# A change to a kernel

A Trainium2 kernel in raw Bass. Each change is traced through the code before it is run; then its result is given, and at the end why.

## The inputs

From the reference program:

~~~python
D_MODEL = 1024
BATCH = 1
SEQ = 256
DEPTH = 2
GRID_W = 64
N_MIXERS = 2
NA_HEADS = 16
NA_HEAD_DIM = D_MODEL // NA_HEADS
NA_KH = 8
NA_KW = 16
DA_HEADS = 8
DA_HEAD_DIM = D_MODEL // (2 * DA_HEADS)
Q_BLOCK = 128
T5_BUCKETS = 32
T5_MAX_DIST = 128
D_FF = 2816
CONV_WIDTH = 3
PLE_DIM = 256
N_NORMS = 5
N_A_LAYERS = (DEPTH + 1) // 2
N_B_LAYERS = DEPTH // 2
EPS = 1e-6
DEPTH_2 = 1
HG_HEADS = 4
HG_KDIM = 128
HG_VDIM = 128
HG_FDIM = HG_HEADS * HG_KDIM
HG_WIDTH = HG_HEADS * HG_VDIM
CHUNK = 64
MLA_HEADS = 4
Q_LORA = 256
KV_LORA = 128
NOPE_DIM = 128
ROPE_DIM = 64
V_DIM = 128
QK_DIM = NOPE_DIM + ROPE_DIM
MLA_WIDTH = MLA_HEADS * V_DIM
QBLOCK = 128
ROPE_THETA = 10000.0
MIX_WIDTH = HG_WIDTH + MLA_WIDTH
IN_SIZES = (HG_FDIM, HG_FDIM, HG_WIDTH, HG_WIDTH, Q_LORA, KV_LORA, ROPE_DIM)
IN_WIDTH = sum(IN_SIZES)
_drawn_inputs = setup_inputs
def setup_inputs(seed=0):
    out = dict(first_inputs(seed))
    for name, value in second_inputs(seed + 1).items():
        if name != "x":
            out[name + "_2"] = value
    return out
def setup_inputs(seed=0):
    import zlib
    import numpy as np
    out = dict(_drawn_inputs(seed))
    spreads = {}
    factors = {'ffn_conv_b': 3.507,
     'ln_ffn1_2': 8.0,
     'ln_mix_2': 6.291,
     'hg_out_norm_2': 26.36,
     'q_a_norm_2': 8.0,
     'kv_a_norm_2': 24.4,
     'ln_ffn2_2': 27.742,
     'ln_ple_2': 64.0,
     'ln_final_2': 8.238,
     'p_2': 3.441,
     'w_ple_gate_2': 5.162,
     'w_ple_proj_2': 3.444}
    for name, (base, spread) in spreads.items():
        noise = np.random.default_rng([zlib.crc32(name.encode()), seed]).standard_normal(out[name].shape)
        drawn = base * np.exp(spread * noise) if base else spread * noise
        out[name] = __import__('jax').numpy.asarray(drawn.astype(out[name].dtype))
    for name, factor in factors.items():
        out[name] = (out[name] * factor).astype(out[name].dtype)
    return out
~~~

## The kernel

This version passes the check below. Parts that the changes do not touch are left out, as marked.

~~~python
from contextlib import ExitStack
import math
import numpy as np
import concourse.bass as bass
from concourse import mybir
ALU = mybir.AluOpType
ACT = mybir.ActivationFunctionType
F32 = mybir.dt.float32
F32R = mybir.dt.float32r
I32 = mybir.dt.int32
AX = mybir.AxisListType
P = 128
S = 256
T = S // P
D = 1024
KT = D // P
BANK = 512
# ... lines 18 to 23 left out
SLAB = 2048
RAW = 3
RING = 5
WORK = 4
NA_HEADS, NA_DIM = 16, 64
# ... lines 29 to 31 left out
BUCKET_LO = [0, 1, 2, 3, 4, 5, 6, 7, 8, 12, 16, 23, 32, 46, 64, 91, S]
HG_HEADS, HG_DIM = 4, 128
HGW = HG_HEADS * HG_DIM
MLA_HEADS, NOPE, ROPE, VD = 4, 128, 64, 128
QK = NOPE + ROPE
QLORA, KVLORA = 256, 128
# ... lines 38 to 44 stand in the diff
N_CONV = 3 * FT + FT
EARLY_UP = FT - 4
COLUMN_SLABS = {0: [0, 1, 4, 5, 8, 9, 10, 11], 3: [2, 3, 4, 5, 8, 9, 10, 11]}
VALUE_SLABS = {0: [2, 6], 3: [0, 6]}
BANK_ORDER = {0: "c0 c1 c2 c3 taps v0.0 v0.1 T0 c4 V0 T1 c5 V1 c6 c7 v1.0 v1.1 T2 V2 T3 c8 V3 c9 c10 o0 c11 c12 c13"
# ... lines 50 to 52 left out
def plan(w):
    slabs = []
    G = {}
    H = {}
    B = {}
# ... lines 58 to 60 left out
    E = {}
    cols = [0, 0]
    X = {}
    ACC = {}
    def stage(name, groups, steps=()):
        G[name] = count["g"]
# ... lines 67 to 74 left out
        H[name] = count["h"]
# ... lines 76 to 87 left out
        if PHASES[ph] in ("na", "da", "mix"):
# ... lines 89 to 98 left out
    def event(name, n, scale, squares, parts=1):
        E[name] = (len(ev), cols[0])
# ... lines 101 to 108 left out
    for ph, kind in enumerate(PHASES):
# ... lines 110 to 147 left out
        elif kind in ("ffn", "glu"):
# ... lines 149 to 234 left out
def two_blocks(nc, w, out):
    slabs, G, H, B, EV, E, X, ACC, FREE, n_cols = plan(w)
    n_slabs = len(slabs)
    ctx = ExitStack()
    with ctx:
        def sb(name, shape, dt=F32):
            return ctx.enter_context(nc.sbuf_tensor(name, shape, dt))
        def sem(name):
            return ctx.enter_context(nc.semaphore(name))
        acc = ctx.enter_context(nc.psum_tensor("acc", [P, 4, BANK], F32))
        work = ctx.enter_context(nc.psum_tensor("work", [P, WORK, BANK], F32))
        raw = sb("raw", [P, RAW, SLAB])
        w_hi = sb("w_hi", [P, RING, SLAB], F32R)
        w_lo = sb("w_lo", [P, RING, SLAB], F32R)
        x = sb("x", [P, T, D])
        xn = sb("xn", [P, T, D])
        pts7 = sb("pts7", [P, 2, BANK])
        hT_both = sb("hT_both", [P, KT, 2, S], F32R)
        hT_hi, hT_lo = hT_both[:, :, 0, :], hT_both[:, :, 1, :]
        aux_hi = sb("aux_hi", [P, 4, S], F32R)
        aux_lo = sb("aux_lo", [P, 4, S], F32R)
        gb = sb("gb", [P, D])
# ... lines 257 to 259 left out
        ident = sb("ident", [P, P])
# ... lines 261 to 265 left out
        rstd = sb("rstd", [P, n_cols])
# ... lines 267 to 279 left out
        def z(a, b, shape=None, parts=P):
            v = Z[0:parts, a:b]
            if shape is None:
                return v
            names = "abcd"[:len(shape)]
            return v.rearrange(f"p ({' '.join(names)}) -> p {' '.join(names)}",
                               **{n: s for n, s in zip(names[1:], shape[1:])})
        qT, kT, vtok = z(0, 2048, (KT, S)), z(2048, 4096, (KT, S)), z(4096, 6144, (T, D))
# ... lines 288 to 301 left out
        gate, A = z(6144, 7168, (T, HGW)), z(9728, 11264, (12, P))
# ... lines 303 to 305 left out
        vrow, crow, wrow = z(11480, 11608), z(11608, 11864, (2, P)), z(12248, 12376)
        lamr, lamp = z(11864, 12120, (2, 2, 64)), z(12120, 12248, (2, 64))
# ... lines 308 to 314 stand in the diff
        hi_done, lo_done = sem("hi_done"), sem("lo_done")
        used, down_done, acc_full = sem("slab_used"), sem("down_done"), sem("acc_full")
        gate_full, gate_read, gate_ready = sem("gate_full"), sem("gate_read"), sem("gate_ready")
        bank_full = [sem(f"bank_full{i}") for i in range(WORK)]
# ... lines 319 to 324 stand in the diff
        t5_loaded, eb_stored = sem("t5_loaded"), sem("eb_stored")
        bias_dma, consts_ready = sem("bias_dma"), sem("consts_ready")
        rpb_loaded, wmask_ready, table_ready = sem("rpb_loaded"), sem("wmask_ready"), sem("table_ready")
        gb_loaded = sem("gb_loaded")
        prow_loaded = sem("prow_loaded")
        sq_done, rstd_done = sem("sq_done"), sem("rstd_done")
        xn_ready, x_ready = sem("xn_ready"), sem("x_ready")
        part_hi, part_ready = sem("part_hi"), sem("part_ready")
        s_full, s_free, max_done = sem("s_full"), sem("s_free"), sem("max_done")
        exp_done, w_ready = sem("exp_done"), sem("w_ready")
        conv_done, act_done = sem("conv_done"), sem("act_done")
        hid_done = sem("hid_done")
        hid_hi_done, hid_ready, sig_done = sem("hid_hi_done"), sem("hid_ready"), sem("sig_done")
        rope_done = sem("rope_done")
        lb_loaded, lb_max, lb_exp = sem("lb_loaded"), sem("lb_max"), sem("lb_exp")
        f_sig, f_ready, lg_ready, kin_ready = sem("f_sig"), sem("f_ready"), sem("lg_ready"), sem("kin_ready")
        a_cleared = sem("a_cleared")
        dec_in, dec_done, qk_ready, mask_ready = sem("dec_in"), sem("dec_done"), sem("qk_ready"), sem("mask_ready")
        turn_full, x_quarter = sem("turn_full"), sem("x_quarter")
        scales_full, scales_ready = sem("scales_full"), sem("scales_ready")
        minus_ready = sem("minus_ready")
        out_scaled, out_half = sem("out_scaled"), sem("out_half")
        out_ready, stored = sem("out_ready"), sem("stored")
        dve_chain, pool_chain = sem("dve_chain"), sem("pool_chain")
        sems = {"used": used, "down": down_done, "acc": acc_full, "gate": gate_full}
        def full(eng, g):
            eng.wait_ge(bank_full[g % WORK], g // WORK + 1)
        def evacuated(eng, g):
            kind, n = FREE[g]
            if kind == "split":
                eng.wait_ge(part_ready, n)
            else:
                eng.wait_ge(bank_free[g % WORK], n)
        def open_bank(pe, g):
            if g >= WORK:
                evacuated(pe, g - WORK)
            return work[:, g % WORK, :]
# ... lines 362 to 381 left out
        def backwards(ap):
            step, n = ap.ap[-1]
            return bass.AP(ap.tensor, ap.offset + step * (n - 1), [*ap.ap[:-1], [-step, n]])
        def window2(ap):
            return bass.AP(ap.tensor, ap.offset, [ap.ap[0], [P, 2], [1, S]])
        def bank(g, a=None):
            v = work[:, g % WORK, :]
            return v if a is None else v.rearrange("p (a b) -> p a b", a=a)
# ... lines 390 to 396 stand in the diff
            return half[:, step // 2 * P:(step // 2 + 1) * P]
        def split_done(eng, ph, t, k):
            eng.wait_ge(part_ready, H[f"n{ph}.{t}"] - 8 + split_order(ph).index(k) + 1)
        def gains_of(ph, k):
# ... lines 401 to 432 left out
        def _(sp):
            for t in range(T):
                sp.dma_start(x[:, t, :], w["x"][0, t * P:(t + 1) * P, :]).then_inc(x_loaded[t], 16)
            for n, (src, k, c, _) in enumerate(slabs):
                if n == RAW:
                    early_rows(sp)
# ... lines 439 to 446 stand in the diff
                sp.dma_start(out[0, t * P:(t + 1) * P, half], xn[:, t, half]).then_inc(stored, 16)
            sp.wait_ge(stored, 16 * 2 * T)
        @block.gpsimd
        def _(pool):
# ... lines 451 to 464 left out
            def powers(name):
                while raised[0] <= names.index(name):
                    i, c = E[names[raised[0]]]
                    n, scale, squares, parts = EV[i]
                    if parts > 1:
                        for p in range(parts):
                            pool.wait_ge(sq_done, squares - parts + p + 1)
                            so_far = ms[:, c + p - 1:c + p] if p else EPS
                            if scale is None:
                                link(pool.tensor_scalar(ms[:, c + p:c + p + 1], ssq[:, c + p:c + p + 1],
                                                        so_far, None, ALU.add))
                            else:
                                link(pool.tensor_scalar(ms[:, c + p:c + p + 1], ssq[:, c + p:c + p + 1],
                                                        scale, so_far, ALU.mult, ALU.add))
                        pool.tensor_tensor(rstd[:, c:c + 1], ms[:, c + parts - 1:c + parts], mhalf[:, 0:1], ALU.pow)                            .then_inc(rstd_done, 1)
                    else:
                        pool.wait_ge(sq_done, squares)
                        link(pool.tensor_scalar(ms[:, c:c + n], ssq[:, c:c + n], scale, EPS, ALU.mult, ALU.add))
                        pool.tensor_tensor(rstd[:, c:c + n], ms[:, c:c + n], mhalf[:, 0:n], ALU.pow)\
                            .then_inc(rstd_done, 1)
                    raised[0] += 1
# ... lines 486 to 491 left out
            link(pool.memset(ident[:, :], 0.0))
# ... lines 493 to 506 stand in the diff
                select(v[:, 0:48], NEG, [(-55, [[1, 48]], 1, ALU.is_ge)], None)
# ... lines 508 to 521 left out
            for b in range(16):
                lo, hi = BUCKET_LO[b], BUCKET_LO[b + 1]
# ... lines 524 to 582 left out
        def _(act):
            fed = [0]
            def feed(upto):
                while fed[0] < min(upto, n_slabs):
                    n = fed[0]
                    act.wait_ge(landed[n % RAW], 16 * (n // RAW + 1))
                    if n >= RING:
                        released(act, n - RING)
                    size = slabs[n][1] * slabs[n][2]
                    act.activation(w_hi[:, n % RING, 0:size], raw[:, n % RAW, 0:size], ACT.Copy).then_inc(hi_done, 1)
                    fed[0] += 1
            def feed_half(i):
# ... lines 595 to 597 left out
                act.wait_ge(landed[n % RAW], 16 * (n // RAW + 1))
# ... lines 599 to 601 left out
                if i == 1:
                    ins.then_inc(hi_done, 1)
                    fed[0] += 1
            def square_sum(junk, v, col, scale=1.0):
                act.activation(junk, v, ACT.Square, scale=scale, accum_out=ssq[:, col:col + 1]).then_inc(sq_done, 1)
            def split(dst, src, scale=1.0):
                act.activation(dst, src, ACT.Copy, scale=scale).then_inc(part_hi, 1)
# ... lines 609 to 616 stand in the diff
                            full(act, G[f"n{ph}.{t}"] + i)
                        k = split_order(ph)[i]
                        split(hT_hi[:, k, t * P:(t + 1) * P], turned_block(ph, t, i), gains_of(ph, k))
            def pre(ph, t, qs=None):
                quarters = ph and PHASES[ph - 1] == "ple" and t == 1
                for q in range(3 if quarters else 2) if qs is None else qs:
                    if q == 1 and quarters:
                        act.wait_ge(x_quarter, ple_index(ph - 1) + 1)
                    elif ph:
                        act.wait_ge(x_ready, 4 * (ph - 1) + 2 * t + min(q, 1) + 1)
                    elif q == 0:
                        act.wait_ge(x_loaded[t], 16)
                    cs = slice(256 + q * 256, 512 + q * 256) if q and quarters else slice(q * 512, (q + 1) * 512)
                    square_sum((pp if ph == 10 else xn)[:, t, cs], x[:, t, cs], E[f"pre{ph}.{t}"][1] + q, 1.0 / 32)
            def post(ph, t, qs=range(2)):
                for q in qs:
                    if ph in ACC:
                        act.wait_ge(acc_full, ACC[ph] + 2 * t + q + 1)
# ... lines 635 to 641 stand in the diff
                    square_sum(junk[:, 2 * t + q, :], acc[:, 2 * t + q, :], E[f"post{ph}.{t}"][1] + q, scale)
            def gates(ph, n):
                i, c = E[f"pre{ph}.{n // 2 if n < 4 else 1}"]
                act.wait_ge(rstd_done, i + 1)
                act.wait_ge(acc_full, ACC[ph] + n + 1)
                dst, src = gate_piece(n)
                act.activation(dst, src, ACT.Sigmoid, scale=rstd[:, c:c + 1]).then_inc(sig_done, 1)
            def attention_end(ph):
# ... lines 650 to 659 left out
                pre(ph + 1, 1, (0,))
                tile_parts(ph + 1, 1, range(4))
                pre(ph + 1, 1, (1,))
                tile_parts(ph + 1, 1, range(4, 8))
            def table(func):
# ... lines 665 to 671 stand in the diff
                    return
                b = B[ph] + 1
                if ph == 2:
                    gates(2, 1)
                    pre(3, 0)
# ... lines 677 to 720 left out
            def evac(g, dst, src, func=ACT.Copy):
                full(act, g)
                act.activation(dst, src, func).then_inc(bank_free[g % WORK], 1)
# ... lines 724 to 731 left out
            def weights_turned(ph, u):
                if ph == 0:
                    if 0 < u < 7:
                        full(act, G[f"V0.{u - 1}"])
                    for j in range(2):
                        dst = pts[:, j, :] if u < 7 else sc[:, j, :]
# ... lines 738 to 743 left out
            def head_squares(ph, u):
                g, c = G[f"V{ph}.{u}"], E[f"o{ph}.{u // 4}"][1]
                full(act, g)
                for a in range(2):
                    col = c + 2 * (u % 4) + 1 - a
                    act.activation(bank(g)[:, S + a * P:S + (a + 1) * P], bank(g)[:, a * P:(a + 1) * P], ACT.Square,
                                   scale=rinv[:, u % 4, a:a + 1], accum_out=ssq[:, col:col + 1]).then_inc(sq_done, 1)
                o = xn[:, 1, u * P:(u + 1) * P]
                act.activation(bass.AP(o.tensor, o.offset, [o.ap[0], [-D, 2], [1, P]]), bank(g)[:, 0:S]
                               .rearrange("p (a b) -> p a b", a=2), ACT.Copy).then_inc(bank_free[g % WORK], 1)
            def output_parts(ph, q):
                hi = aux_hi if q == 0 else hT_hi
                for j in range(2):
                    for t in range(T):
# ... lines 758 to 760 left out
                        else:
                            act.wait_ge(part_ready, H[f"o{ph}.{q}"] - 3 + t)
                        split(hi[:, ks, tile], src, subg[:, 0:1] if ph == 3 else 1.0)
            def columns_out(ph, n):
                g, f = G[f"c{ph}.{n}"], n // 4 * 2 + n % 2
                if n // 2 % 2 == 0:
                    evac(g, backwards(qT[:, f, :].rearrange("p (t c) -> p t c", t=T)),
                         bank(g)[:, 0:S].rearrange("p (t c) -> p t c", t=T))
# ... lines 769 to 780 stand in the diff
                unit_exps(0, 1)
                weights_turned(0, 0)
# ... lines 783 to 819 stand in the diff
                unit_exps(0, 7)
                weights_turned(0, 6)
# ... lines 822 to 894 left out
            def ffn(ph, kind):
                b, c0, d0 = B[ph], B[f"tiles{ph}"], B[f"down{ph}"]
# ... lines 897 to 949 left out
            def gains(src, n):
                act.dma_start(gb[:, 0:n], bass.AP(src.tensor, src.offset, [[0, P], [1, n]])).then_inc(gb_loaded, 16)
            def mixer(b):
# ... lines 953 to 1022 left out
                for t in range(T):
                    full(act, G["hi"] + t)
                    act.activation(hv[:, t, :], bank(G["hi"] + t), ACT.Copy, scale=root(t))\
                        .then_inc(bank_free[(G["hi"] + t) % WORK], 1)
# ... lines 1027 to 1040 left out
                for t in range(T):
                    act.activation(gate[:, t, :], acc[:, t, :], ACT.Copy, scale=root(t)).then_inc(gate_read, 1)
# ... lines 1043 to 1055 left out
                for t in range(T):
                    full(act, G["ho"] + t)
                    for h in range(HG_HEADS):
                        square_sum(xn[:, t, h * P:(h + 1) * P], bank(G["ho"] + t)[:, h * P:(h + 1) * P],
                                   E[f"hg{t}"][1] + h)
                for t in range(T):
# ... lines 1062 to 1082 stand in the diff
            act.activation(lame[:, :], lamc[:, 0:2], ACT.Exp).then_inc(lam_exp, 1)
            for ph, kind in enumerate(PHASES):
                b = B[ph]
                if ph in (1, 2, 4, 5, 8):
                    gains({1: w["norm_g"][0, 3], 2: w["norm_g"][1, 1], 4: w["norm_g"][1, 3],
                           5: w["hg_out_norm_2"][0].rearrange("h c -> (h c)"), 8: w["ln_final_2"]}[ph], HGW if ph == 5 else D)
# ... lines 1089 to 1102 left out
            act.wait_ge(rstd_done, i + 1)
            act.wait_ge(out_scaled, 1)
            act.activation(xn[:, 1, 0:512], xn[:, 1, 0:512], ACT.Copy, scale=rstd[:, c:c + 1]).then_inc(out_half, 1)
# ... lines 1106 to 1108 left out
        def _(dve):
            links, fed = [0], [0]
# ... lines 1111 to 1114 left out
            def feed(upto):
                while fed[0] < min(upto, n_slabs):
                    n = fed[0]
                    dve.wait_ge(hi_done, n + 1)
                    size = slabs[n][1] * slabs[n][2]
                    dve.tensor_tensor(w_lo[:, n % RING, 0:size], raw[:, n % RAW, 0:size],
                                      w_hi[:, n % RING, 0:size].bitcast(F32), ALU.subtract).then_inc(lo_done, 1)
                    fed[0] += 1
            def feed_half(i):
                n = fed[0]
                half = slices(slabs[n][1] * slabs[n][2] // 2)[i]
                dve.wait_ge(hi_done, n + 1)
                ins = dve.tensor_tensor(w_lo[:, n % RING, half], raw[:, n % RAW, half],
                                        w_hi[:, n % RING, half].bitcast(F32), ALU.subtract)
                if i == 1:
                    ins.then_inc(lo_done, 1)
# ... lines 1131 to 1133 left out
            def split(lo, src, hi, n, gain=None):
# ... lines 1135 to 1140 left out
                ins.then_inc(part_ready, 1)
            def tile_parts(ph, t, steps=range(8)):
                if ph < 10:
                    for i in steps:
                        k, tile = split_order(ph)[i], slice(t * P, (t + 1) * P)
                        split(hT_lo[:, k, tile], turned_block(ph, t, i), hT_hi[:, k, tile],
                              H[f"n{ph}.{t}"] - 8 + i + 1, gains_of(ph, k))
            def normed(ph, t):
                if f"n{ph}.{t}" in X:
                    i, c = E[f"pre{ph}.{t}"]
                    dve.wait_ge(rstd_done, i + 1)
                    for q in range(2):
                        half = slice(q * 512, (q + 1) * 512)
                        dve.tensor_scalar(xn[:, t, half], x[:, t, half], rstd[:, c:c + 1], None, ALU.mult)\
                            .then_inc(xn_ready, 1)
            def post_scaled(ph, t, qs=range(2)):
                i, c = E[f"post{ph}.{t}"]
                i_gain = {0: 0, 1: 1, 3: 2, 4: 3}[ph]
                if t == 0:
                    dve.wait_ge(gb_loaded, 16 * (i_gain + 1))
# ... lines 1161 to 1167 stand in the diff
                                                       op0=ALU.mult, op1=ALU.mult)
                    else:
                        ins = dve.tensor_tensor(xn[:, t, half], acc[:, 2 * t + q, :], gb[:, half], ALU.mult)
                if 1 in qs:
                    link(ins)
            def post_added(ph, t):
                i, c = E[f"post{ph}.{t}"]
                dve.wait_ge(rstd_done, i + 1)
# ... lines 1176 to 1188 left out
            def add(t, q):
                dve.wait_ge(acc_full, ACC[7] + 2 * t + q + 1)
                xv = x[:, t, q * 512:(q + 1) * 512]
                dve.tensor_tensor(xv, acc[:, 2 * t + q, :], xv, ALU.add).then_inc(x_ready, 1)
# ... lines 1193 to 1207 left out
            def first_rows_out():
                i, c = E["pre10.0"]
                dve.wait_ge(rstd_done, i + 1)
# ... lines 1211 to 1283 left out
            def expand(u):
# ... lines 1285 to 1288 left out
                dst = bias[:, 2 * (u % 2):2 * (u % 2) + 2, :]
# ... lines 1290 to 1320 left out
            def output(u):
# ... lines 1322 to 1326 left out
                dve.tensor_tensor(bass.AP(o.tensor, o.offset, [o.ap[0], [-D, 2], [64, 2], [1, 64]]),
                                  bass.AP(v.tensor, v.offset, [v.ap[0], [64, 2], [P, 2], [1, 64]]),
                                  bass.AP(r.tensor, r.offset, [r.ap[0], [1, 2], [2, 2], [0, 64]]), ALU.mult)\
                    .then_inc(bank_free[g % WORK], 1)
            def scaled_outputs(ph, q):
                i, c = E[f"o{ph}.{q}"]
                dve.wait_ge(rstd_done, i + 3)
# ... lines 1334 to 1340 left out
            def output_parts(ph, q):
                hi, lo = (aux_hi, aux_lo) if q == 0 else (hT_hi, hT_lo)
                for j in range(2):
                    for t in range(T):
# ... lines 1345 to 1357 stand in the diff
                feed(b + 5)
# ... lines 1359 to 1368 stand in the diff
                feed(b + 10)
# ... lines 1370 to 1384 stand in the diff
                scores(0, 7)
                feed(b + 16)
# ... lines 1387 to 1457 left out
            def ffn(ph, kind):
                b, c0, d0 = B[ph], B[f"tiles{ph}"], B[f"down{ph}"]
# ... lines 1460 to 1464 left out
                for c in range(FT):
# ... lines 1466 to 1478 left out
                    else:
                        link(scaled)
                        dst = cbuf[:, c % 2, :]
# ... lines 1482 to 1542 left out
            def mixer(b):
# ... lines 1544 to 1664 left out
                def gated(t):
                    i, c = E[f"hg{t}"]
                    dve.wait_ge(rstd_done, i + 1)
                    g, v = G["ho"] + t, xn[:, t, 0:HGW]
                    dve.tensor_tensor(v.rearrange("p (h c) -> p h c", h=4), bank(g, 4),
                                      over(rstd[:, c:c + 4], P), ALU.mult).then_inc(bank_free[g % WORK], 1)
# ... lines 1671 to 1675 left out
                for t in range(T):
                    tile = slice(t * P, (t + 1) * P)
                    split(hT_lo[:, 0:4, tile], bank(G["om"] + t, 4), hT_hi[:, 0:4, tile], H["om"] - 1 + t)
# ... lines 1679 to 1685 stand in the diff
                link(dve.tensor_tensor(lamp, lamr[:, :, 0, :], lamr[:, :, 1, :], ALU.mult))
                dve.tensor_reduce(lamc[:, 0:2], lamp, AX.X, ALU.add).then_inc(lam_sum, 1)
            def rotary():
# ... lines 1689 to 1704 left out
                for c in (c1, c2, c3):
                    link(dve.scalar_tensor_tensor(out=rot, in0=turns, scalar=-c, in1=src, op0=ALU.mult, op1=ALU.add))
# ... lines 1707 to 1719 stand in the diff
                dve.tensor_scalar(lamc[:, 3:4], lamc[:, 2:3], LAMBDA_INIT, None, ALU.subtract)
                g = G["taps"]
                full(dve, g)
                dve.tensor_copy(convT[:, :, :], bank(g)[:, 0:2 * N_CONV].rearrange("p (l c) -> p l c", l=2))
                dve.tensor_copy(vecT[:, N_EARLY:N_VEC], bank(g)[:, 2 * N_CONV:2 * N_CONV + N_VEC - N_EARLY])
                dve.tensor_copy(vecT[:, KT:N_EARLY], bank(g)[:, 2 * N_CONV + N_VEC - N_EARLY + KT:2 * N_CONV + N_VEC])\
                    .then_inc(bank_free[g % WORK], 1)
                evacuated(dve, g)
                dve.tensor_scalar(subg[:, :], vecT[:, G_SUBLN:G_SUBLN + 1], 1.0 - LAMBDA_INIT, None, ALU.mult)
# ... lines 1729 to 1745 left out
            dve.wait_ge(rstd_done, i + 1)
            dve.wait_ge(out_scaled, 3)
            dve.tensor_scalar(xn[:, 1, 512:D], xn[:, 1, 512:D], rstd[:, c:c + 1], None, ALU.mult).then_inc(out_ready, 1)
        @block.tensor
        def _(pe):
# ... lines 1751 to 1754 left out
            def slab(n):
                pe.wait_ge(lo_done, n + 1)
                k, c = slabs[n][1:3]
                return [r[:, n % RING, 0:k * c].rearrange("p (k n) -> p k n", k=k) for r in (w_hi, w_lo)]
# ... lines 1759 to 1762 left out
            def cols(i, n=P):
                return slice(i * n, (i + 1) * n)
            def turn(g, blocks):
# ... lines 1766 to 1769 left out
                ins.then_inc(bank_full[g % WORK], 1)
            def columns(g, n):
# ... lines 1772 to 1776 left out
                ins.then_inc(bank_full[g % WORK], 1)
            def turn_x(ph, t):
                if ph == 10:
                    return
                if PHASES[ph] == "ple":
                    b = [open_bank(pe, G[f"n{ph}.{t}"] + i) for i in range(2)]
                    for k in range(KT):
                        if k % 4 == 0:
                            pe.wait_ge(x_ready, 4 * (ph - 1) + 2 * t + k // 4 + 1)
# ... lines 1786 to 1791 stand in the diff
                        whole = PHASES[ph - 1] == "ple" and t == 1
# ... lines 1793 to 1802 left out
                    ins.then_inc(turn_full, 1)
            def turn_scales(ph):
                for t in range(T):
                    i, c = E[f"pre{ph}.{t}"]
                    pe.wait_ge(rstd_done, i + 1)
                    ins = pe.transpose(acc[:, 0, cols(t)], over(rstd[:, c], P), ident[:, :])
                ins.then_inc(scales_full, 1)
            def keep_busy(n):
                for _ in range(n):
                    pe.matmul(work[:, WORK - 1, 0:P], ident[:, :], ident[:, :], start=True, stop=True)
            def turn_taps():
                pe.wait_ge(taps_loaded, 16 * 4)
                g = G["taps"]
                d = open_bank(pe, g)
                for l in range(2):
                    pe.transpose(d[:, l * N_CONV:(l + 1) * N_CONV], crow[0:N_CONV, l, :],
                                 ident[0:N_CONV, 0:N_CONV])
                n = N_VEC - N_EARLY
                pe.wait_ge(late_rows_loaded, 16 * 6)
                pe.transpose(d[:, 2 * N_CONV:2 * N_CONV + n], wrow[0:n, :], ident[0:n, 0:n])
                pe.wait_ge(rows_loaded, 16 * 6)
                ins = pe.transpose(d[:, 2 * N_CONV + n:2 * N_CONV + N_VEC], vrow[0:N_EARLY, :],
                                   ident[0:N_EARLY, 0:N_EARLY])
                ins.then_inc(bank_full[g % WORK], 1)
            def rows(g, n, width):
                for kh in range(2):
                    v = slab(n + kh)
                    for t in range(T):
# ... lines 1831 to 1834 left out
                        if kh == 1:
                            ins.then_inc(bank_full[(g + t) % WORK], 1)
                        elif t == 1:
                            ins.then_inc(used, 1)
            def value_rows(ph, half, kh, t):
# ... lines 1840 to 1846 left out
                if kh == 1:
                    ins.then_inc(bank_full[g % WORK], 1)
# ... lines 1849 to 1888 left out
            def half_columns(ph, n):
                v, g = slab(B[ph] + COLUMN_SLABS[ph][n // 2]), G[f"c{ph}.{n}"]
                b = open_bank(pe, g)
                for k in range(KT):
# ... lines 1893 to 1915 stand in the diff
                if u >= 2:
                    pe.wait_ge(s_free, units_before[ph] + u - 1)
                for a in range(2):
                    for j in range(2):
                        p = slice(j * 64, j * 64 + 64)
# ... lines 1921 to 1931 left out
            def unit_values(ph, u):
                g = G[f"V{ph}.{u}"]
                b = open_bank(pe, g)
                for j in range(2 if ph == 0 else 1):
                    evacuated(pe, G[f"T{ph}.{u}"] + j)
                    if ph == 0:
                        wt, n, c0 = (pts if u < 7 else sc)[:, j, :], NA_DIM, (2 * u + j) * NA_DIM
                    else:
                        wt, n, c0 = pts[:, u % 2, :], P, u * P
# ... lines 1941 to 1944 left out
                ins.then_inc(bank_full[g % WORK], 1)
# ... lines 1946 to 1952 left out
            def output_piece(ph, kh, t, half, ks=range(4)):
# ... lines 1954 to 1957 left out
                for k in ks:
                    if half == 0 and k % 2 == 0:
                        pe.wait_ge(part_ready, H[f"o{ph}.{kh}"] - 3 + k + t)
# ... lines 1961 to 1964 left out
                if kh == 1:
                    ins.then_inc(acc_full, 1)
# ... lines 1967 to 1977 stand in the diff
                value_rows(0, 0, 1, 0)
                unit_turn(0, 0)
                value_rows(0, 0, 1, 1)
                half_columns(0, 4)
# ... lines 1982 to 2092 left out
            def ffn(ph):
                b0, c0 = B[ph], B[f"tiles{ph}"]
# ... lines 2095 to 2172 left out
            def mixer(b):
# ... lines 2174 to 2189 left out
                    tile_rows(G["hi"] + t, b + 8, HGW, t, kh)
# ... lines 2191 to 2201 left out
                def scores(u):
                    p = slice(64 * (u % 2), 64 * (u % 2) + 64)
                    for a in range(2):
                        dst = acc[:, u, cols(a, S)]
# ... lines 2206 to 2345 left out
                ins.then_inc(bank_full[g % WORK], 1)
# ... lines 2347 to 2349 left out
                for t in range(T):
# ... lines 2351 to 2357 left out
                    ins.then_inc(bank_full[(G["ho"] + t) % WORK], 1)
# ... lines 2359 to 2364 left out
                for t in range(T):
                    pe.wait_ge(part_ready, H["om"] - 1 + t)
                    for half in range(2):
                        acc_piece(n + 2 + half, t, half, 0, False, True).then_inc(acc_full, 1)
# ... lines 2369 to 2385 stand in the diff
                elif kind in ("ffn", "glu"):
                    ffn(ph)
                elif kind == "mix":
# ... lines 2389 to 2411 left out
~~~

## The check

Each version is built for the chip and then run in the instruction-level simulator with its race detector on. The run must end, and the outputs must be finite and agree with the reference within bounds. A version can fail by a data race, a semaphore race, a deadlock, NaN or inf, wrong values, a read of memory that it has not written, or a refusal by the build. The simulator fills memory that was never written with NaN and refuses most reads of bytes that still belong to an earlier tile. The race detector takes semaphore waits and drains, with what follows from them, as order. Queue order serves between TensorE's matmuls and transposes, except in the row-tile case below; on another engine it does not order a compute instruction's write after an earlier compute instruction's read, whatever the distance. It also counts as data races, when nothing orders them, two engines on one PSUM bank and 32-partition quadrant, reads included; two matmuls from different row tiles of one tiling mode into one bank and quadrant; and two Pool instructions in which different Q7 cores both read or both write the same 16 partitions, the cores being counted from each operand's start partition. A wait on an engine's compute instruction covers its earlier compute instructions. Most reads of SBUF or PSUM bytes last written under another tensor's name are refused, padding included.

## Change 1, to the kernel above

~~~diff
--- before.py
+++ after.py
@@ -38,7 +38,8 @@
 CHUNK = 64
 LEVELS = [64, 32, 16, 8, 4, 2, 1, 0]
 PHASES = ["na", "ffn", "ple", "da", "ffn", "ple", "glu", "mix", "glu", "ple"]
-UNSCALED = [1, 4, 6, 7, 8]
+UNSCALED = [0, 1, 4, 6, 7, 8]
+SCALED_OUT = [1, 4]
 GAIN = [0, 8, 16, 24, 32, 40, 48, 56, 64, 72]
 G_QA, G_SUBLN, N_VEC = 80, 83, 84
 N_EARLY = 56
@@ -308,7 +309,7 @@
         invf, ang, rot, turns = z(4096, 4128), z(4128, 4256, (2, T, 32)), z(4256, 4384), z(4384, 4512)
         ebr = z(9216, 9728, None, 8)
         junk = z(10240, 12288, (4, BANK))
-        rb, rb7 = z(12504, 12760), gb[:, HGW + S:HGW + 2 * S]
+        rb, rb7, rb0 = z(12504, 12760), gb[:, HGW + S:HGW + 2 * S], pts7[:, 0, 0:S]
         tT = sb("tT", [8, 32])
         eb_dram = nc.dram_tensor("eb", (8, 512), F32, kind="Internal").ap()
         landed = [sem(f"landed{i}") for i in range(RAW)]
@@ -319,6 +320,7 @@
         bank_free = [sem(f"bank_free{i}") for i in range(WORK)]
         x_loaded = [sem(f"x_loaded{i}") for i in range(T)]
         taps_loaded = sem("taps_loaded")
+        first_half, first_hi = sem("first_half"), sem("first_hi")
         first_row, rows_loaded, late_rows_loaded, ident_ready, freq_ready = sem("first_row"), sem("rows_loaded"), sem("late_rows_loaded"), sem("ident_ready"), sem("freq_ready")
         lam_loaded, lam_sum, lam_exp = sem("lam_loaded"), sem("lam_sum"), sem("lam_exp")
         pos_loaded, rot_ready, trig_ready = sem("pos_loaded"), sem("rot_ready"), sem("trig_ready")
@@ -390,7 +392,7 @@
         ACC_TURN = [(ph, t) for ph, kind in enumerate(PHASES) if kind != "ple" for t in range(T)]
         BLOCKS = [0, 4, 1, 5, 2, 6, 3, 7]
         def split_order(ph):
-            return list(range(KT)) if PHASES[ph] == "ple" else BLOCKS
+            return list(range(KT)) if PHASES[ph] == "ple" or ph == 0 else BLOCKS
         FIRST_UP = [(k, i) for ks in (BLOCKS[:4], BLOCKS[4:]) for i in range(2) for k in ks]
         def turned_block(ph, t, step):
             half = acc[:, 2 * t + step % 2, :] if (ph, t) in ACC_TURN else bank(G[f"n{ph}.{t}"] + step % 2)
@@ -439,8 +441,12 @@
                     tap_rows(sp)
                 if n >= RAW:
                     sp.wait_ge(lo_done, n - RAW + 1)
-                sp.dma_start(raw[:, n % RAW, 0:k * c].rearrange("p (k n) -> p k n", k=k), src)\
-                    .then_inc(landed[n % RAW], 16)
+                dst = raw[:, n % RAW, 0:k * c].rearrange("p (k n) -> p k n", k=k)
+                if n == 0:
+                    sp.dma_start(dst[:, 0:4, :], src[:, 0:4, :]).then_inc(first_half, 16)
+                    sp.dma_start(dst[:, 4:8, :], src[:, 4:8, :]).then_inc(landed[0], 16)
+                else:
+                    sp.dma_start(dst, src).then_inc(landed[n % RAW], 16)
             for i, (t, q) in enumerate(((0, 0), (0, 1), (1, 1))):
                 half = slice(q * 512, (q + 1) * 512)
                 sp.wait_ge(out_ready, i + 1)
@@ -493,14 +499,21 @@
             select(ident[:, :], 1.0, [(0, [[-1, P]], 1, ALU.not_equal)], ident_ready)
             link(pool.memset(mhalf[:, :], -0.5))
             late_rows(pool)
-            powers("pre0.1")
-            pool.wait_ge(landed[0], 16)
-            pool.tensor_copy(w_hi[:, 0, :], raw[:, 0, :]).then_inc(hi_done, 1)
             for i in range(32):
                 ins = pool.memset(invf[:, i:i + 1], float(np.float32(10000.0) ** np.float32(-i / 32)))
             ins.then_inc(freq_ready, 1)
-            pool.wait_ge(hi_done, 2)
+            first, second = slice(0, SLAB // 2), slice(SLAB // 2, SLAB)
+            pool.wait_ge(first_half, 16)
+            pool.tensor_copy(w_hi[:, 0, first], raw[:, 0, first]).then_inc(first_hi, 1)
+            pool.wait_ge(landed[0], 16)
+            pool.tensor_copy(w_hi[:, 0, second], raw[:, 0, second]).then_inc(hi_done, 1)
+            pool.wait_ge(first_hi, 1)
+            pool.tensor_tensor(w_lo[:, 0, first], raw[:, 0, first], w_hi[:, 0, first].bitcast(F32), ALU.subtract)
+            pool.wait_ge(hi_done, 1)
+            pool.tensor_tensor(w_lo[:, 0, second], raw[:, 0, second], w_hi[:, 0, second].bitcast(F32), ALU.subtract)\
+                .then_inc(lo_done, 1)
             load_rpb(0)
+            powers("pre0.1")
             link(pool.memset(wmask[:, :], 0.0))
             for half in range(2):
                 v = wmask[half * 64:half * 64 + 64, :]
@@ -609,8 +622,12 @@
             def tile_parts(ph, t, steps=range(8)):
                 if ph < 10:
                     for i in steps:
+                        if ph == 0 and i % 4 == 0:
+                            act.wait_ge(turn_full, 2 * t + i // 4 + 1)
                         if i >= 2:
                             act.wait_ge(part_ready, H[f"n{ph}.{t}"] - 8 + i - 1)
+                        elif ph == 0:
+                            pass
                         elif (ph, t) in ACC_TURN:
                             act.wait_ge(turn_full, 2 * ACC_TURN.index((ph, t)) + i + 1)
                         else:
@@ -635,7 +652,7 @@
                     else:
                         act.wait_ge(down_done, B[f"down{ph}"] + FT - 1 + 2 * t + q)
                     scale = 1.0 / 32
-                    if ph in UNSCALED:
+                    if ph in SCALED_OUT:
                         i, c = E[f"pre{ph}.{t}"]
                         act.wait_ge(rstd_done, i + 1)
                         scale = rstd[:, c:c + 1]
@@ -665,7 +682,7 @@
                 act.activation(spare[:, :], ident[:, 0:1], func)
             def scales_out(ph):
                 act.wait_ge(scales_full, UNSCALED.index(ph) + 1)
-                act.activation(rb7 if ph == 7 else rb, acc[:, 0, 0:S], ACT.Copy).then_inc(scales_ready, 1)
+                act.activation({0: rb0, 7: rb7}.get(ph, rb), acc[:, 0, 0:S], ACT.Copy).then_inc(scales_ready, 1)
             def gated_end(ph):
                 if ph + 1 in UNSCALED:
                     gated_end_unscaled(ph)
@@ -769,12 +786,16 @@
                 else:
                     evac(g, kT[:, f, :], bank(g)[:, 0:S])
             def values_out(ph, half, t):
-                g = G[f"v{ph}.{half}.{t}"]
-                evac(g, vtok[:, t, half * 512:(half + 1) * 512], bank(g))
+                g, dst = G[f"v{ph}.{half}.{t}"], vtok[:, t, half * 512:(half + 1) * 512]
+                if ph == 0:
+                    i, c = E[f"pre0.{t}"]
+                    full(act, g)
+                    act.wait_ge(rstd_done, i + 1)
+                    act.activation(dst, bank(g), ACT.Copy, scale=rstd[:, c:c + 1]).then_inc(bank_free[g % WORK], 1)
+                else:
+                    evac(g, dst, bank(g))
             def attention0():
                 b = B[0]
-                columns_out(0, 2)
-                columns_out(0, 3)
                 feed(b + 4)
                 unit_exps(0, 0)
                 feed(b + 5)
@@ -783,37 +804,26 @@
                 values_out(0, 0, 0)
                 values_out(0, 0, 1)
                 feed(b + 7)
-                columns_out(0, 4)
                 weights_turned(0, 1)
                 feed(b + 8)
-                columns_out(0, 5)
                 feed(b + 9)
-                columns_out(0, 6)
                 feed(b + 10)
-                columns_out(0, 7)
                 unit_exps(0, 2)
                 unit_exps(0, 3)
                 values_out(0, 1, 0)
                 weights_turned(0, 2)
                 values_out(0, 1, 1)
                 weights_turned(0, 3)
+                gains(w["norm_g"][0, 1], D)
                 feed(b + 11)
-                columns_out(0, 8)
                 feed(b + 12)
-                columns_out(0, 9)
                 feed(b + 13)
-                columns_out(0, 10)
                 output_parts(0, 0)
-                columns_out(0, 11)
                 feed(b + 14)
-                columns_out(0, 12)
                 unit_exps(0, 4)
                 unit_exps(0, 5)
-                columns_out(0, 13)
-                columns_out(0, 14)
                 weights_turned(0, 4)
                 feed(b + 15)
-                columns_out(0, 15)
                 feed(b + 16)
                 weights_turned(0, 5)
                 unit_exps(0, 6)
@@ -1062,21 +1072,20 @@
                     full(act, G["om"] + t)
                     split(hT_hi[:, 0:4, t * P:(t + 1) * P], bank(G["om"] + t, 4))
             act.dma_start(vrow[0:KT, :], rows[0][0].rearrange("(r p) -> r p", p=P)).then_inc(first_row, 16)
-            for t in range(T):
-                pre(0, t)
             act.dma_start(z(11864, 12120), bass.AP(w["da_lambda"].tensor, 0, [[0, P], [1, 256]])).then_inc(lam_loaded, 16)
             with nc.allow_non_contiguous_dma(reason="256 positions and 256 table entries, once"):
                 act.dma_start(posi[:, :], w["positions_2"][0].rearrange("(t p) -> p t", p=P)).then_inc(pos_loaded, 16)
                 act.dma_start(tT[:, :], w["t5_table"].rearrange("b h -> h b")).then_inc(t5_loaded, 16)
-            gains(w["norm_g"][0, 1], D)
+            pre(0, 0, (0,))
             evacuated(act, G["vec"])
             tile_parts(0, 0)
             tile_parts(0, 1)
+            pre(0, 0, (1,))
+            pre(0, 1)
             act.wait_ge(hi_done, 1)
             fed[0] = 1
             feed(3)
-            columns_out(0, 0)
-            columns_out(0, 1)
+            scales_out(0)
             act.wait_ge(rot_ready, 1)
             act.activation(trig[:, :, :, :].rearrange("p a b c -> p (a b c)"), rot, ACT.Sin).then_inc(trig_ready, 1)
             act.wait_ge(lam_sum, 1)
@@ -1161,7 +1170,7 @@
                 for q in qs:
                     dve.wait_ge(sq_done, EV[i][2] - 1 + q)
                     half = slice(q * 512, (q + 1) * 512)
-                    if ph in UNSCALED:
+                    if ph in SCALED_OUT:
                         r = E[f"pre{ph}.{t}"][1]
                         ins = dve.scalar_tensor_tensor(out=xn[:, t, half], in0=acc[:, 2 * t + q, :],
                                                        scalar=rstd[:, r:r + 1], in1=gb[:, half],
@@ -1345,13 +1354,26 @@
                         src, ks, tile = output_half(ph, q, t, j)
                         split(lo[:, ks, tile], src, hi[:, ks, tile], H[f"o{ph}.{q}"] - 3 + 2 * j + t,
                               subg[:, 0:1] if ph == 3 else None)
+            def column_scaled(n):
+                g, f = G[f"c0.{n}"], n // 4 * 2 + n % 2
+                if n == 0:
+                    dve.wait_ge(scales_ready, UNSCALED.index(0) + 1)
+                full(dve, g)
+                src, roots = [v.rearrange("p (t c) -> p t c", t=T) for v in (bank(g)[:, 0:S], rb0)]
+                dst = (kT if n // 2 % 2 else qT)[:, f, :].rearrange("p (t c) -> p t c", t=T)
+                dve.tensor_tensor(dst if n // 2 % 2 else backwards(dst), src, roots, ALU.mult)\
+                    .then_inc(bank_free[g % WORK], 1)
             def attention0():
                 b = B[0]
+                column_scaled(0)
+                column_scaled(1)
                 feed(b + 3)
+                column_scaled(2)
+                column_scaled(3)
+                taps_out()
                 expand(0)
                 scores(0, 0)
                 expand(1)
-                taps_out()
                 feed(b + 4)
                 scores(0, 1)
                 expand(2)
@@ -1359,10 +1381,14 @@
                 expand(3)
                 feed(b + 6)
                 feed(b + 7)
+                column_scaled(4)
                 output(0)
+                feed(b + 8)
+                column_scaled(5)
                 output(1)
-                feed(b + 8)
                 feed(b + 9)
+                column_scaled(6)
+                column_scaled(7)
                 scores(0, 2)
                 expand(4)
                 scores(0, 3)
@@ -1370,15 +1396,23 @@
                 expand(5)
                 output(2)
                 output(3)
+                column_scaled(8)
                 feed(b + 11)
+                column_scaled(9)
                 feed(b + 12)
+                column_scaled(10)
                 output_parts(0, 0)
+                column_scaled(11)
                 scores(0, 4)
                 expand(6)
+                column_scaled(12)
                 scores(0, 5)
                 feed(b + 13)
+                column_scaled(13)
                 expand(7)
+                column_scaled(14)
                 feed(b + 14)
+                column_scaled(15)
                 feed(b + 15)
                 scores(0, 6)
                 output(4)
@@ -1679,7 +1713,6 @@
             g = G["vec"]
             full(dve, g)
             dve.tensor_copy(vecT[:, 0:KT], bank(g)[:, 0:KT]).then_inc(bank_free[g % WORK], 1)
-            normed(0, 0)
             evacuated(dve, g)
             def lambdas():
                 dve.wait_ge(lam_loaded, 16)
@@ -1707,13 +1740,13 @@
                     src = rot
                 link(dve.tensor_scalar(rot[:, 64:128], rot[:, 64:128], math.pi / 2, None, ALU.add))
                 dve.tensor_scalar(rot, rot, 3.1415925, -3.1415925, ALU.min, ALU.max).then_inc(rot_ready, 1)
-            tile_parts(0, 0, range(4))
-            normed(0, 1)
-            tile_parts(0, 0, range(4, 8))
+            tile_parts(0, 0)
             tile_parts(0, 1)
-            feed(2)
             lambdas()
             rotary()
+            dve.wait_ge(lo_done, 1)
+            fed[0] = 1
+            feed(2)
             def taps_out():
                 dve.wait_ge(lam_exp, 1)
                 link(dve.tensor_tensor(lamc[:, 2:3], lame[:, 1:2], lame[:, 0:1], ALU.subtract))
@@ -1786,6 +1819,13 @@
                         ins = pe.transpose(b[k % 2][:, cols(k // 2)], x[:, t, cols(k)], ident[:, :])
                         if k >= KT - 2:
                             ins.then_inc(bank_full[(G[f"n{ph}.{t}"] + k % 2) % WORK], 1)
+                    return
+                if ph == 0:
+                    pe.wait_ge(x_loaded[t], 16)
+                    for k in range(KT):
+                        ins = pe.transpose(acc[:, 2 * t + k % 2, cols(k // 2)], x[:, t, cols(k)], ident[:, :])
+                        if k % 4 == 3:
+                            ins.then_inc(turn_full, 1)
                     return
                 for q in range(2):
                     if ph in UNSCALED:
@@ -1893,23 +1933,27 @@
                     ins = product3(b[:, 0:S], both(v, every, k, cols(n % 2)), both(hT, every, k, every),
                                    k == 0, k == KT - 1)
                 ins.then_inc(bank_full[g % WORK], 1)
-            def first_columns():
-                v = w_hi[:, 0, :].rearrange("p (k n) -> p k n", k=KT)
-                pe.wait_ge(hi_done, 1)
+            def first_columns(n):
+                hi, b = w_hi[:, n, :].rearrange("p (k n) -> p k n", k=KT), []
                 for c in range(2):
-                    b = open_bank(pe, G[f"c0.{c}"])
-                    for k in BLOCKS:
-                        if c == 0:
-                            split_done(pe, 0, 1, k)
-                        for part in (hT_hi, hT_lo):
-                            pe.matmul(b[:, 0:S], v[:, k, cols(c)], part[:, k, :], start=k == 0 and part is hT_hi, stop=False)
-                v = slab(0)[1]
+                    b.append(open_bank(pe, G[f"c0.{2 * n + c}"])[:, 0:S])
+                if n:
+                    pe.wait_ge(hi_done, n + 1)
+                for k in range(KT):
+                    if n == 0:
+                        split_done(pe, 0, 1, k)
+                        if k == 0:
+                            pe.wait_ge(first_hi, 1)
+                        if k == 4:
+                            pe.wait_ge(hi_done, 1)
+                    for c in range(2):
+                        pe.matmul(b[c], hi[:, k, cols(c)], hT_hi[:, k, :], start=k == 0, stop=False)
+                        pe.matmul(b[c], hi[:, k, cols(c)], hT_lo[:, k, :], start=False, stop=False)
+                lo = slab(n)[1]
                 for c in range(2):
-                    g = G[f"c0.{c}"]
                     for k in range(KT):
-                        ins = pe.matmul(work[:, g % WORK, 0:S], v[:, k, cols(c)], hT_hi[:, k, :],
-                                        start=False, stop=k == KT - 1)
-                    ins.then_inc(bank_full[g % WORK], 1)
+                        ins = pe.matmul(b[c], lo[:, k, cols(c)], hT_hi[:, k, :], start=False, stop=k == KT - 1)
+                    ins.then_inc(bank_full[G[f"c0.{2 * n + c}"] % WORK], 1)
             def unit_scores(ph, u):
                 for i in range(2):
                     evacuated(pe, G[f"c{ph}.{4 * (u // 2) + 2 * i + u % 2}"])
@@ -1967,11 +2011,11 @@
                 elif t == 1:
                     ins.then_inc(used, 1)
             def attention0():
-                first_columns()
-                half_columns(0, 2)
-                half_columns(0, 3)
+                first_columns(0)
+                turn_scales(0)
+                first_columns(1)
+                turn_taps()
                 unit_scores(0, 0)
-                turn_taps()
                 value_rows(0, 0, 0, 0)
                 unit_scores(0, 1)
                 value_rows(0, 0, 0, 1)
@@ -2369,17 +2413,16 @@
                         if t == 1 and half == 0:
                             turn_x(8, 0)
             pe.wait_ge(ident_ready, 1)
-            keep_busy(10)
+            keep_busy(2)
             pe.wait_ge(first_row, 16)
             turn(G["vec"], [vrow[0:KT, :]])
-            keep_busy(5)
+            keep_busy(4)
             turn_x(0, 0)
-            keep_busy(8)
             for ph, kind in enumerate(PHASES):
                 if kind in ("na", "da"):
                     if ph == 0:
                         turn_x(0, 1)
-                        keep_busy(2)
+                        keep_busy(6)
                         attention0()
                     else:
                         attention3()
~~~

### Trace

1. The hunks in order:
 - `UNSCALED` gains phase 0; a new `SCALED_OUT = [1, 4]` takes over its post-scale use.
 - `rb0` is `pts7[:, 0, 0:S]`; semaphores `first_half` and `first_hi` are added.
 - `split_order(0)` becomes `range(8)`.
 - SP loads slab 0 as two DMAs, on `first_half` and `landed[0]`.
 - Pool makes both `w_hi` and `w_lo` of slab 0 in halves; `powers("pre0.1")` moves later.
 - ACT `tile_parts` has phase-0 waits on `turn_full` at i = 0 and 4.
 - `post` and `post_scaled` test `SCALED_OUT`; `scales_out` can write `rb0`.
 - `values_out` scales by `rstd` in phase 0; all `columns_out(0, n)` calls go; `gains` moves.
 - The ACT prologue is reordered: `pre(0, ...)` is split around `tile_parts`, and `scales_out(0)` is added.
 - DVE gains `column_scaled(0..15)`; `normed(0, t)` goes; slab 0 is no longer fed by DVE.
 - PE `turn_x(0, t)` transposes raw `x` into acc banks 2t and 2t+1; `first_columns` takes n; `turn_scales(0)` is added; `turn_taps` moves; the `keep_busy` counts change.

2. `UNSCALED` indices. `scales_out` waits on `UNSCALED.index(ph) + 1`. Phase 0 takes 1 and the others move up by one; `turn_scales(0)` adds one increment of `scales_full` to match. `SCALED_OUT` keeps phase 0 out of the second scaling in `post`; of the old list, the post phases in the `i_gain` table 0, 1, 3, 4 are exactly 1 and 4. Closed.

3. Slab 0. Would the two DMAs confuse `landed[0]`? It still receives 16 for n = 0, and `first_half` is waited on once, at 16. Pool copies elements 0:1024 and signals `first_hi`, then copies 1024:2048 and signals `hi_done` = 1. The subtracts wait on `first_hi` and `hi_done`, so the eight Q7 cores have their semaphore wait, as the Trainium skill's GPSIMD page requires where a later Pool instruction reads an earlier one's output. All operands are in SBUF. `lo_done` = 1 follows the last subtract. DVE does `dve.wait_ge(lo_done, 1)`, sets `fed[0] = 1`, then feeds slab 1, giving 2. ACT waits for `hi_done` >= 1 before its own increment. The counts have one order.

4. Layout of the phase-0 transposes. PE writes `acc[:, 2 * t + k % 2, cols(k // 2)]`. Readers take `turned_block(0, t, i)`, whose half is `acc[:, 2t + i % 2, :]`, with columns `i // 2 * P`. With `split_order(0)` the identity, k = i, so block 5 at t = 0 sits in bank 1, columns 256:384 on both sides. The values agree.

5. Timing of those transposes. The PE lines are:
 `for k in range(KT): ins = pe.transpose(acc[:, 2 * t + k % 2, cols(k // 2)], ...)` and `if k % 4 == 3: ins.then_inc(turn_full, 1)`.
 For t = 0, k = 0, 2 write bank 0 and k = 1, 3 write bank 1; `turn_full` becomes 1 when k = 3 completes. Then k = 4 writes bank 0 columns 256:384, k = 5 bank 1, k = 6 bank 0, k = 7 bank 1; `turn_full` becomes 2.
 ACT, at i = 0, runs `act.wait_ge(turn_full, 2 * t + i // 4 + 1)`, which is 1, and then reads acc bank 0, columns 0:128, on all 128 partitions. At i = 1 the branch is `pass`, so it reads bank 1 at once.
 Question: does anything hold k = 4 until those reads finish, or the reads until k = 7 is done?

6. Test of both directions.
 - PE side: the only wait in this branch is `pe.wait_ge(x_loaded[t], 16)`, before the loop. Between k = 3 and k = 4 there is nothing, and no wait on `part_hi` or `part_ready`.
 - ACT side: ahead of `tile_parts(0, 0)` stand three DMA starts, `pre(0, 0, (0,))`, which needs `x_loaded[0]`, and `evacuated(act, G["vec"])`. The last covers PE's `turn(G["vec"], ...)`, which is issued before `turn_x(0, 0)`, so it says nothing about k = 4 to 7.
 - DVE's `split` follows ACT's `part_hi`, so it reads bank 0 for step 0 under the same weak wait.
 The write by k = 4 into bank 0 and ACT's step-0 read of bank 0 are therefore unordered. They touch different columns, but the Trainium skill's PSUM page states that two engines on one bank and 32-partition quadrant collide whether the columns are disjoint or not, and that a guard must go by bank. The check counts the same pair as a data race.

7. Is the same shape safe elsewhere? The "ple" branch also alternates banks by `k % 2`, but signals `bank_full` only at `k >= KT - 2`, when each bank's last block is written. The earlier phase-0 order, BLOCKS, alternated source blocks 0, 4, 1, 5 between two banks, with the waits for i = 0 and 1 taking one count each; the new form drops that per-bank completion. At t = 1 the same thing recurs with banks 2 and 3: `turn_full` = 3 releases ACT while k = 4 to 7 still write. There ACT may reach the wait late in time, but lateness is not order.

8. Remaining places. ACT step i waits for DVE step i-2, so ACT on bank i % 2 and DVE step i-1 on the other bank do not meet. `turn_scales(0)` overwrites acc bank 0 after `first_columns(0)`, which waits `split_done(pe, 0, 1, k)` for every k; those DVE splits come after all t = 0 reads. Closed.

9. Chain for the scales: Pool `powers` → `rstd_done` → PE `turn_scales` → `scales_full` → ACT `rb0` → `scales_ready` → DVE `column_scaled(0)` → `bank_free`. `taps` reuses an earlier bank only after that free, and PE issues `first_columns(1)` before it, as BANK_ORDER lists c2 and c3 before taps. DVE feeds slab 1 before `column_scaled(0)`, so `slab(1)` is satisfied. No cycle appears in the printed lines.

10. `first_columns` accumulation. c and c+1 lie in separate banks, each with `start=k == 0` on its first matmul only, and every k has hi·hi, hi·lo, then lo·hi. `first_hi` covers k = 0 to 3 and `hi_done` k = 4 to 7. Values with the deferred row scale are consistent: q and k through `rb0`, v through `scale=rstd`.

11. Weighing. Slab halves, indices, scaling and the bank order close. The fault in steps 5 and 6 needs no unlucky schedule: no semaphore path exists between the k = 4 transpose and ACT's first read of acc bank 0. It lies at the very start of the run, ahead of any other candidate. The forecast is a PSUM bank conflict reported as a data race between TensorE and ScalarE (or VectorE) on acc bank 0 or 1.

Verdict before the run: it fails with a data race (chance of passing: 4 in 100).

### Result

The version failed with a data race.

~~~text
PsumBankConflict: PSUM bank conflict (core 0): Activation READ(acc) and the earlier PE WRITE(acc) both use PSUM bank 0, partitions 0-31, and nothing orders them: the earlier instruction is PE instruction #14 and engine Activation is only synchronized with PE instructions through #11.
Prior Instruction I-5699 :  PE Matmult out=[dt.float32@acc_set+384:[[2048, 128], [1, 128]]] in=[dt.float32@ident_set:[[128, 128], [1, 128]], dt.float32@x_set+768:[[2048, 128], [1, 128]]] start_tensor_calc=True stop_tensor_calc=True is_transpose=True tile_size=(128, 128) tile_position=(0, 0) 
Current Instruction I-942 : ACT Activation wait:S[turn_full]>=1 out=[dt.float32r@hT_both_set:[[4096, 128], [1, 128]]] in=[dt.float32@acc_set:[[2048, 128], [1, 128]], 0, dt.float32@vecT_set:[[84, 128], [1, 1]], 0] func=ActivationFunctionType.Copy  update:S[part_hi]++1
~~~

## Trying a fix

Steps 5 and 6 found it: PE instruction #14 is the k = 6 transpose (acc offset 384, x offset 768); Activation's `turn_full` >= 1 covers PE only through #11, k = 3. Each count must mean one finished bank, which keeps the early start.

~~~diff
--- before.py
+++ after.py
@@ -623,6 +623,6 @@
                 if ph < 10:
                     for i in steps:
-                        if ph == 0 and i % 4 == 0:
-                            act.wait_ge(turn_full, 2 * t + i // 4 + 1)
+                        if ph == 0 and i < 2:
+                            act.wait_ge(turn_full, 2 * t + i + 1)
                         if i >= 2:
                             act.wait_ge(part_ready, H[f"n{ph}.{t}"] - 8 + i - 1)
@@ -1823,7 +1823,7 @@
                 if ph == 0:
                     pe.wait_ge(x_loaded[t], 16)
-                    for k in range(KT):
+                    for k in (0, 2, 4, 6, 1, 3, 5, 7):
                         ins = pe.transpose(acc[:, 2 * t + k % 2, cols(k // 2)], x[:, t, cols(k)], ident[:, :])
-                        if k % 4 == 3:
+                        if k >= KT - 2:
                             ins.then_inc(turn_full, 1)
                     return
~~~

PE now finishes bank 2t with k = 6 and bank 2t + 1 with k = 7, and ACT waits for one count before step 0 and the next before step 1, so no read meets a PE write in its bank. DVE follows `part_hi`. Totals stay two per t, and block positions are unchanged. The remaining risk is a second fault in the reordered phase 0, partly in left-out lines. Chance of passing: 77 in 100.

The patched version passed the check.

The run confirms the cause: with each bank finished before its count, the check passes (the patched version was not run on a chip). The patch cures the fault. "Each count must mean one finished bank" is too strong: ACT waiting for both counts at step 0 would also do. "keeps the early start" holds for step 0 alone: step 1 and those after it now wait for all eight transposes. The same lines mend t = 1.

## Why change 1 failed

The deciding rule, in the check and on the Trainium skill's PSUM page, goes by bank and quadrant, not by column. Before the change, ACT's `2 * ACC_TURN.index((ph, t)) + i + 1` took one count for step 0 and the next for step 1, likely one per finished bank: PE's `ins.then_inc(turn_full, 1)` is printed, but the transposes before it are left out. The page reports status 1004 and wrong read data on overlap, so a chip would be exposed too; not run.

The trace in hindsight. Steps 5 and 6 decided it. Step 6 named k = 4, while the message names a later write of the same unordered group.

A slip: step 6's "three DMA starts" is false, since four are printed before `tile_parts(0, 0)`: `vrow`, `z(11864, 12120)`, `posi` and `tT`. The conclusion does not depend on it. Step 3 also overstates the GPSIMD page, which asks for the wait where a Pool instruction reads partitions that a different core wrote; here the printed operands of the slab 0 work take all 128 partitions, so each core reads back its own. The waits still give the check an order that it takes.

Step 7's account of the earlier order rests partly on left-out lines of `turn_x`; its second case, banks 2 and 3 at t = 1, is gone in the patched version. That version's pass also settles, for the checker, the doubts closed in steps 2, 3, 9 and 10.

To carry over. When a count releases a reader of PSUM on another engine, list which banks and 32-partition quadrants the producer still writes after that increment; the reader must touch none of them, whatever its columns, unless a further wait orders the two.
